# A change to a kernel

A Trainium2 kernel in Tile for eight cores. Each change is traced through the code before it is run; then its result is given, and at the end why.

## The inputs

From the reference program:

~~~python
D_MODEL = 1024
BATCH = 1
SEQ = 512
DEPTH = 1
HEAD_DIM = 64
D_MIX = D_MODEL
SWA_WIDTH = D_MIX // 2
MOBA_WIDTH = D_MIX - SWA_WIDTH
SWA_Q_HEADS = SWA_WIDTH // HEAD_DIM
SWA_KV_HEADS = 2
SWA_KV_WIDTH = SWA_KV_HEADS * HEAD_DIM
MOBA_HEADS = MOBA_WIDTH // HEAD_DIM
N_HEADS_TOTAL = SWA_Q_HEADS + MOBA_HEADS
WINDOW = 128
SWA_BLOCK = 128
MOBA_BLOCK = 256
MOBA_TOPK = 3
MOBA_QCHUNK = 32
NUM_BUCKETS = 32
MAX_DISTANCE = 1024
PLE_DIM = 256
RMS_EPS = 1e-6
IN_SPLITS = (SWA_WIDTH, SWA_KV_WIDTH, SWA_KV_WIDTH, SWA_WIDTH,
             MOBA_WIDTH, MOBA_WIDTH, MOBA_WIDTH, MOBA_WIDTH)
IN_COLS = sum(IN_SPLITS)
kernel_name = "hybrid_swa_sink_moba_t5bias_ple"
_drawn_inputs = setup_float32
def setup_float32(seed: int = 0) -> dict:
    key = jax.random.key(0)
    ks = jax.random.split(key, 12)
    f32 = jnp.float32
    return {
        "x": jax.random.normal(ks[0], (BATCH, SEQ, D_MODEL), f32),
        "p": jax.random.normal(ks[1], (DEPTH, BATCH, SEQ, PLE_DIM), f32),
        "norm_in": 1.0 + 0.02 * jax.random.normal(ks[2], (DEPTH, D_MODEL), f32),
        "w_in": jax.random.normal(ks[3], (DEPTH, D_MODEL, IN_COLS), f32) * D_MODEL ** -0.5,
        "sinks": 0.5 * jax.random.normal(ks[4], (DEPTH, SWA_Q_HEADS), f32),
        "rel_bias": 0.5 * jax.random.normal(ks[5], (NUM_BUCKETS, N_HEADS_TOTAL), f32),
        "w_out": jax.random.normal(ks[6], (DEPTH, D_MIX, D_MODEL), f32) * D_MIX ** -0.5,
        "ple_norm": 1.0 + 0.02 * jax.random.normal(ks[7], (DEPTH, D_MODEL), f32),
        "w_ple_gate": jax.random.normal(ks[8], (DEPTH, D_MODEL, D_MODEL), f32) * D_MODEL ** -0.5,
        "w_ple_proj": jax.random.normal(ks[9], (DEPTH, PLE_DIM, D_MODEL), f32) * (0.5 * PLE_DIM ** -0.5),
        "final_norm": 1.0 + 0.02 * jax.random.normal(ks[10], (D_MODEL,), f32),
    }
def setup_float32(seed=0):
    import zlib
    import numpy as np
    out = dict(_drawn_inputs(seed))
    spreads = {}
    factors = {'norm_in': 8.0,
     'sinks': 54.619,
     'ple_norm': 64.0,
     'final_norm': 8.539,
     'p': 7.411,
     'w_ple_gate': 8.0,
     'w_ple_proj': 7.444}
    for name, (base, spread) in spreads.items():
        noise = np.random.default_rng([zlib.crc32(name.encode()), seed]).standard_normal(out[name].shape)
        drawn = base * np.exp(spread * noise) if base else spread * noise
        out[name] = __import__('jax').numpy.asarray(drawn.astype(out[name].dtype))
    for name, factor in factors.items():
        out[name] = (out[name] * factor).astype(out[name].dtype)
    return out
def setup_inputs():
    return {k: jnp.asarray(v).astype(jnp.bfloat16) for k, v in setup_float32(0).items()}
~~~

## The kernel

This version passes the check below.

~~~python
import math
from contextlib import ExitStack
import numpy as np
import ml_dtypes
import concourse.bass as bass
import concourse.tile as tile
from concourse import mybir
from concourse.kernels.custom_comms.operand import get_peer_info
from concourse.libnrt import PhysicalAddress, logical_to_physical_core_id
F32 = mybir.dt.float32
BF = mybir.dt.bfloat16
F16 = mybir.dt.float16
F32R = mybir.dt.float32r
ALU = mybir.AluOpType
ACTF = mybir.ActivationFunctionType
AX = mybir.AxisListType
GROUPS = [list(range(8))]
NEG = -1.0e30
EPS = 1e-6
MS = 1.0 / 64.0
def input_shard_spec():
    return {}
def _bucket(d):
    n = max(int(d), 0)
    if n < 16:
        return n
    v = np.float32(np.log(np.float32(n) / np.float32(16))) / np.float32(math.log(1024 / 16)) * np.float32(16)
    return min(16 + int(v), 31)
def _onehots():
    oh = np.zeros((33, 1024), np.float32)
    for y in range(640):
        d = 511 - y
        if d >= 0:
            oh[_bucket(d), y] = 1.0
        else:
            oh[32, y] = NEG
    for y in range(384):
        d = 255 - y
        if 0 <= d < 128:
            oh[_bucket(d), 640 + y] = 1.0
        else:
            oh[32, 640 + y] = NEG
    return oh.astype(ml_dtypes.bfloat16)
def kernel(tc, ins, outs):
    nc = tc.nc
    x = ins["x"][0]
    p = ins["p"][0][0]
    w_in = ins["w_in"][0]
    w_out = ins["w_out"][0]
    w_gate = ins["w_ple_gate"][0]
    w_proj = ins["w_ple_proj"][0]
    out = outs[0][0]
    oh_d = nc.inline_tensor(_onehots(), "bias_onehot")
    rv_d = nc.dram_tensor("rv_scratch", [1024], BF)
    engs = {mybir.EngineType.PE, mybir.EngineType.Activation, mybir.EngineType.DVE,
            mybir.EngineType.Pool, mybir.EngineType.SP}
    with (
        tc.sbuf_pool(name="sb", bufs=1) as sb,
        tc.sbuf_pool(name="att", bufs=1) as att,
        tc.psum_pool(name="ps", bufs=1) as ps,
        tc.manual_schedule(engines=engs),
        ExitStack() as stack,
    ):
        def bank(i, shape, dt, name):
            return ps.tile(shape, dt, name=name, tag="b%d" % i)
        def warm(b_, n_, w=512):
            w_ = bank(b_, [128, 512], F32, "wrm")
            for _ in range(n_):
                nc.tensor.matmul(w_[:, 0:w], zt[:, 0:128], zt[:, 0:w], start=True, stop=True)
        def hold(dma, after):
            tc.add_manual_dep(dma.ins, after.ins.name, mybir.DependencyInfo(mybir.DependencyClass.Sync, mybir.DependencyReason.DATA), reason="keep the DMA engines free for the exchange")
        tab = sb.tile([33, 16], BF, name="tab")
        nc.vector.memset(tab[:], 1.0)
        zt = sb.tile([128, 512], BF, name="zt")
        nc.vector.memset(zt[:], 0.0)
        tl = sb.tile([128, 1], F32, name="tl")
        nc.scalar.activation(tl[:], zt[:, 0:1], ACTF.Exp)
        nc.scalar.dma_start(out=tab[0:32, :], in_=ins["rel_bias"][:, :])
        oh = sb.tile([33, 1024], BF, name="oh")
        nc.scalar.dma_start(out=oh[:], in_=oh_d[:, :])
        cst = sb.tile([128, 256], BF, name="cst")
        nc.gpsimd.memset(cst[:], 1.0)
        nc.gpsimd.affine_select(out=cst[:, 0:128], in_=cst[:, 0:128], compare_op=ALU.is_equal, fill=0.0, base=0, pattern=[[-1, 128]], channel_multiplier=1)
        gg = sb.tile([16, 128], BF, name="gg")
        nc.gpsimd.dma_start(out=gg[0:8, :], in_=ins["norm_in"][0].rearrange("(k p) -> k p", p=128))
        nc.gpsimd.dma_start(out=gg[8:16, :], in_=ins["ple_norm"][0].rearrange("(k p) -> k p", p=128))
        xs = sb.tile([128, 4, 1024], BF, name="xs")
        for t in range(4):
            nc.sync.dma_start(out=xs[:, t, :], in_=x[t * 128:(t + 1) * 128, :])
        pid = nc.sync.partition_id()
        warm(7, 6)
        ident = cst[:, 0:128]
        anti = cst[:, 128:256]
        pidg = nc.gpsimd.partition_id()
        tc2 = sb.tile([33, 2], BF, name="tc2")
        nc.gpsimd.tensor_copy(out=tc2[:].rearrange("p (s o) -> p s o", o=1),
                              in_=tab[:].rearrange("p (s h) -> p s h", s=2)[:, :, bass.ds(pidg, 1)])
        id32 = sb.tile([128, 128], F32, name="id32")
        nc.gpsimd.tensor_copy(out=id32[:], in_=ident)
        id16 = sb.tile([128, 128], F16, name="id16")
        nc.gpsimd.tensor_copy(out=id16[:], in_=ident)
        nc.gpsimd.affine_select(out=anti, in_=anti, compare_op=ALU.is_equal, fill=0.0, base=-127, pattern=[[1, 128]], channel_multiplier=1)
        mhalf = sb.tile([128, 4], F32, name="mhalf")
        nc.gpsimd.memset(mhalf[:], -0.5)
        sel = sb.tile([4, 4, 128], F32R, name="sel")
        nc.gpsimd.tensor_copy(out=sel[:], in_=ident[0:4, 0:4].unsqueeze(2).broadcast_to([4, 4, 128]))
        idm = sb.tile([128, 32], BF, name="idm")
        nc.gpsimd.tensor_scalar(out=idm[:], in0=cst[:, bass.ds((pidg % 4) * 32, 32)], scalar1=MS, scalar2=None, op0=ALU.mult)
        sink = sb.tile([128, 8], BF, name="sink")
        nc.gpsimd.dma_start(out=sink[:], in_=ins["sinks"][0:1, :].broadcast_to([128, 8]))
        mA = [sb.tile([128, 8, 32], F16, name="mA%d" % c) for c in range(2)]
        ev = [sb.tile([128, 2, 1024], BF, name="ev%d" % c) for c in range(2)]
        cc = stack.enter_context(tc.collective(replica_groups=GROUPS, shared_outs=[t[:] for t in mA + ev], sems=7))
        W = sb.tile([128, 8, 8, 64], BF, name="W")
        SEG = [(0, 1), (1280, 1), (512, 4), (1792, 1), (768, 1), (2816, 1), (640, 4), (2304, 1)]
        def load_w(s):
            o, dv = SEG[s]
            h = pid if dv == 1 else pid // 4
            nc.sync.dma_start(
                out=W[:, :, s, :],
                in_=w_in[:, o:o + 512 // dv].rearrange("(k p) c -> p k c", p=128)[:, :, bass.ds(h * 64, 64)],
            )
        TB = sb.tile([128, 512], BF, name="TB")
        TS = sb.tile([128, 256], BF, name="TS")
        BB = sb.tile([128, 512], BF, name="BB")
        BS = sb.tile([128, 256], BF, name="BS")
        za = [sb.tile([128, 257], F32, name="za%d" % i) for i in range(4)]
        nsk = sb.tile([128, 1], F32, name="nsk")
        rvc = sb.tile([128, 8], F32, name="rvc")
        rv = sb.tile([8, 128], BF, name="rv")
        wo = sb.tile([128, 8, 1024], BF, name="wo")
        wg = sb.tile([128, 8, 1024], BF, name="wg")
        wp = sb.tile([128, 2, 1024], BF, name="wp")
        pm = sb.tile([32, 2, 256], BF, name="pm")
        fn = sb.tile([128, 256], BF, name="fn")
        xm = sb.tile([128, 2, 1024], BF, name="xm")
        gn = sb.tile([128, 256], BF, name="gn")
        xg = sb.tile([128, 8, 512], F16, name="xg")
        ss = sb.tile([128, 5], F32, name="ss")
        sqj = sb.tile([128, 1024], BF, name="sqj")
        sqj2 = sb.tile([128, 1024], BF, name="sqj2")
        rm = sb.tile([128, 4], F32, name="rm")
        r1 = sb.tile([128, 4], F32, name="r1")
        rh = sb.tile([128, 4], F32, name="rh")
        rg = sb.tile([128, 4], F32, name="rg")
        rT = sb.tile([4, 128], F32R, name="rT")
        rbc = sb.tile([128, 512], F32, name="rbc")
        gf = sb.tile([128, 16], F32, name="gf")
        xt = [bank(k, [128, 2, 512], BF, "xt%d" % k) for k in range(4)]
        def xpose(t, ks=range(8)):
            for k in ks:
                nc.tensor.transpose(xt[k // 2][:, k % 2, t * 128:(t + 1) * 128], xs[:, t, k * 128:(k + 1) * 128], ident)
        def sq_act(t, c0, c1, o):
            nc.scalar.activation(sqj[:, c0:c1], xs[:, t, c0:c1], ACTF.Square, accum_out=ss[:, o:o + 1])
        def sq_dve(t, c0, c1, o):
            nc.vector.scalar_tensor_tensor(
                out=sqj2[:, c0:c1], in0=xs[:, t, c0:c1], scalar=1.0, in1=xs[:, t, c0:c1],
                op0=ALU.mult, op1=ALU.mult, accum_out=ss[:, o:o + 1])
        xpose(0)
        sq_dve(0, 0, 1024, 0)
        sq_act(1, 0, 1024, 1)
        rvp = bank(6, [128, 8], F32, "rvp")
        for j in range(8):
            h = 1 if j < 5 else 0
            nc.tensor.matmul(rvp[:, j:j + 1], oh[:, j * 128:(j + 1) * 128], tc2[:, h:h + 1], start=(j == 0), stop=True, skip_group_check=True)
        gps = bank(4, [128, 16], BF, "gps")
        nc.tensor.transpose(gps[:], gg[:], ident[0:16, 0:16])
        nc.vector.tensor_copy(out=rvc[:], in_=rvp[:])
        nc.vector.tensor_copy(out=gf[:], in_=gps[:])
        xpose(1, range(0, 4))
        rvt = bank(5, [8, 128], F32, "rvt")
        nc.tensor.transpose(rvt[:], rvc[:], id32[:])
        nc.vector.tensor_copy(out=rv[:], in_=rvt[:])
        xpose(1, range(4, 8))
        xpose(2)
        sq_act(2, 0, 1024, 2)
        xpose(3)
        sq_dve(3, 0, 512, 3)
        sq_act(3, 512, 1024, 4)
        warm(7, 3)
        KO = [0, 2, 1, 3, 4, 6, 5, 7]
        for n_, k in enumerate(KO):
            src = xt[k // 2][:, k % 2, :]
            if k in (0, 1, 6):
                nc.scalar.activation(xg[:, k, :], src, ACTF.Copy, scale=gf[:, k:k + 1])
            else:
                nc.vector.tensor_scalar(out=xg[:, k, :], in0=src, scalar1=gf[:, k:k + 1], scalar2=None, op0=ALU.mult)
            if n_ == 1:
                nc.vector.tensor_tensor(out=ss[:, 3:4], in0=ss[:, 3:4], in1=ss[:, 4:5], op=ALU.add)
                nc.vector.tensor_scalar(out=rm[:], in0=ss[:, 0:4], scalar1=1.0 / 1024, scalar2=EPS, op0=ALU.mult, op1=ALU.add)
                nc.gpsimd.tensor_tensor(out=r1[:], in0=rm[:], in1=mhalf[:], op=ALU.pow)
                nc.gpsimd.tensor_scalar(out=nsk[:], in0=sink[:, bass.ds(pidg, 1)], scalar1=-1.0, scalar2=None, op0=ALU.mult)
                for i in range(4):
                    nc.gpsimd.tensor_copy(out=za[i][:, 256:257], in_=nsk[:])
        for s in range(4):
            load_w(s)
        nc.sync.dma_start(out=rv_d[:].rearrange("(a b) -> a b", a=8), in_=rv[:])
        load_w(4)
        rva = rv_d[:]
        load_w(5)
        nc.sync.dma_start(out=TB[:], in_=bass.AP(rva.tensor, 0, [[1, 128], [1, 512]]))
        nc.sync.dma_start(out=TS[:], in_=bass.AP(rva.tensor, 640, [[1, 128], [1, 256]]))
        for s in range(6, 8):
            load_w(s)
        big = []
        for k in range(0, 8, 2):
            for h in range(2):
                big.append(nc.sync.dma_start(
                    out=wo[h * 64:(h + 1) * 64, k:k + 2],
                    in_=w_out[h * 512 + k * 64:h * 512 + (k + 2) * 64, :].rearrange("(s p) n -> p s n", p=64),
                ))
        for dst, src, kn in ((wg, w_gate, 8), (wp, w_proj, 2)):
            for k in range(kn):
                for h in range(2):
                    big.append(nc.sync.dma_start(out=dst[:, k, h * 512:(h + 1) * 512], in_=src[k * 128:(k + 1) * 128, h * 512:(h + 1) * 512]))
        for n in range(4, len(big)):
            hold(big[n], big[n - (4 if n < 8 else 6)])
        qT = sb.tile([128, 512], F16, name="qT")
        kT = sb.tile([128, 512], F16, name="kT")
        qps = bank(7, [128, 512], F32, "qps")
        kps = [bank(5, [128, 256], F32, "kps0"), bank(6, [128, 256], F32, "kps1")]
        rbp = bank(0, [128, 512], F32, "rbp")
        for k in KO:
            nc.tensor.matmul(qps[:], W[:, k, 0:2, :].rearrange("p a b -> p (a b)"), xg[:, k, :], start=(k == KO[0]), stop=(k == KO[-1]))
            if k == KO[-3]:
                rtp = bank(4, [4, 128], F32, "rtp")
                nc.tensor.transpose(rtp[:], r1[:], id32[:])
        nc.vector.tensor_copy(out=rT[:], in_=rtp[:])
        def k_proj(c, ks):
            for k in ks:
                nc.tensor.matmul(kps[c][:], W[:, k, 2:4, :].rearrange("p a b -> p (a b)"), xg[:, k, c * 256:(c + 1) * 256], start=(k == KO[0]), stop=(k == KO[-1]))
        k_proj(0, KO[:2])
        for t in range(4):
            nc.tensor.matmul(rbp[:, t * 128:(t + 1) * 128], sel[:, t, :], rT[:], start=True, stop=True)
        k_proj(0, KO[2:])
        bsp = bank(4, [128, 256], F32, "bsp")
        nc.tensor.matmul(bsp[:], anti, TS[:], start=True, stop=True)
        bbp = bank(1, [128, 512], F32, "bbp")
        nc.tensor.matmul(bbp[:], anti, TB[:], start=True, stop=True)
        for c in range(2):
            nc.scalar.copy(rbc[:, c * 256:(c + 1) * 256], rbp[:, c * 256:(c + 1) * 256])
        nc.scalar.activation(BS[:], bsp[:], ACTF.Copy, scale=-1.0)
        nc.scalar.activation(BB[:], bbp[:], ACTF.Copy, scale=-1.0)
        nc.vector.tensor_scalar(out=rh[:], in0=r1[:], scalar1=0.5 * MS, scalar2=None, op0=ALU.mult)
        nc.vector.tensor_scalar(out=rg[:], in0=r1[:], scalar1=0.5, scalar2=None, op0=ALU.mult)
        f1 = sb.tile([128, 32], F32, name="f1")
        fold = sb.tile([128, 4, 32], F32, name="fold")
        nc.vector.tensor_reduce(f1[:], ident.rearrange("p (b m) -> p m b", m=32), axis=AX.X, op=ALU.add)
        nc.gpsimd.dma_start(out=pm[:], in_=p.rearrange("(c n) f -> n c f", c=2)[bass.ds(pidg * 32, 32)])
        for t_, v_ in ((gn, ins["ple_norm"][0]), (fn, ins["final_norm"])):
            for q in range(4):
                nc.gpsimd.dma_start(out=t_[q * 32:(q + 1) * 32, :], in_=v_[q * 256:(q + 1) * 256].unsqueeze(0).broadcast_to([32, 256]))
        for c in range(2):
            nc.gpsimd.tensor_copy(out=xm[:, c:c + 1, :], in_=xs[:, bass.ds(pidg // 4 + 2 * c, 1), :])
        nc.gpsimd.tensor_copy(out=fold[:], in_=f1[:].unsqueeze(1).broadcast_to([128, 4, 32]))
        def evac_q(c):
            cs = slice(c * 256, (c + 1) * 256)
            nc.vector.scalar_tensor_tensor(out=qT[:, cs], in0=qps[:, cs], scalar=-0.125, in1=rbc[:, cs], op0=ALU.mult, op1=ALU.mult)
        def evac_k(c):
            cs = slice(c * 256, (c + 1) * 256)
            nc.vector.tensor_tensor(out=kT[:, cs], in0=kps[c][:], in1=rbc[:, cs], op=ALU.mult)
        v = sb.tile([128, 4, 128], F16, name="v")
        th = sb.tile([128, 4, 128], F32, name="th")
        sg = sb.tile([128, 4, 128], F32, name="sg")
        vgp = {}
        def proj(c, s, tl_=(0, 1)):
            if 0 in tl_:
                vgp[c, s] = bank(3 if (c, s) == (1, 4) else s // 2 - 2, [128, 2, 128], F32, "vg%d%d" % (c, s))
            for t in tl_:
                for k in range(8):
                    nc.tensor.matmul(
                        vgp[c, s][:, t, :], xg[:, k, (2 * c + t) * 128:(2 * c + t + 1) * 128],
                        W[:, k, s:s + 2, :].rearrange("p a b -> p (a b)"),
                        start=(k == 0 and t == 0), stop=(k == 7), skip_group_check=True,
                    )
        def half(c):
            return slice(2 * c, 2 * c + 2)
        def v_evac(c):
            nc.vector.tensor_tensor(out=v[:, half(c)], in0=vgp[c, 6][:], in1=rh[:, half(c)].unsqueeze(2).broadcast_to([128, 2, 128]), op=ALU.mult)
        def g_tanh(c):
            for t in range(2):
                nc.scalar.activation(th[:, 2 * c + t], vgp[c, 4][:, t, :], ACTF.Tanh, scale=rg[:, 2 * c + t:2 * c + t + 1])
        def g_silu(c):
            nc.vector.scalar_tensor_tensor(out=sg[:, half(c)], in0=th[:, half(c)], scalar=1.0, in1=vgp[c, 4][:], op0=ALU.add, op1=ALU.mult)
        mixT = [sb.tile([128, 256], F16, name="mixT%d" % c) for c in range(2)]
        st = {}
        def lo_(i):
            return 0 if i else 128
        def scores(i):
            n = 128 * (i + 1)
            lo = lo_(i)
            Sa = bank(2 + 2 * (i % 2), [128, 256], F32, "Sa%d" % i)
            Sb = bank(3 + 2 * (i % 2), [128, 512], F32, "Sb%d" % i)
            nc.tensor.matmul(Sa[:, lo:256], qT[0:64, i * 128:(i + 1) * 128], kT[0:64, 128 * (i - 1) + lo:128 * (i + 1)], start=True, stop=True)
            nc.tensor.matmul(Sb[:, 0:n], qT[64:128, i * 128:(i + 1) * 128], kT[64:128, 0:n], start=True, stop=True)
            st[i] = dict(Sa=Sa, Sb=Sb)
            st[i]["nm"] = att.tile([128, 2], F32, name="nm%d" % i)
            st[i]["sums"] = att.tile([128, 2], F32, name="sums%d" % i)
        def max_a(i):
            lo = lo_(i)
            nc.vector.tensor_tensor_reduce(out=za[i][:, lo:256], in0=st[i]["Sa"][:, lo:256], in1=BS[:, lo:256],
                                           scale=1.0, scalar=nsk[:], op0=ALU.add, op1=ALU.min, accum_out=st[i]["nm"][:, 0:1])
        def max_b(i):
            n = 128 * (i + 1)
            st[i]["zb"] = att.tile([128, 512], F32, name="zb%d" % i)
            nc.vector.tensor_tensor_reduce(out=st[i]["zb"][:, 0:n], in0=st[i]["Sb"][:, 0:n], in1=BB[:, 512 - n:512],
                                           scale=1.0, scalar=3.0e38, op0=ALU.add, op1=ALU.min, accum_out=st[i]["nm"][:, 1:2])
        def exp_a(i):
            d, lo = st[i], lo_(i)
            d["Pa"] = att.tile([128, 257], F16, name="Pa%d" % i)
            nc.scalar.activation(d["Pa"][:, lo:257], za[i][:, lo:257], ACTF.Exp, bias=d["nm"][:, 0:1], scale=-1.0, accum_out=d["sums"][:, 0:1])
        def exp_b(i):
            d, n = st[i], 128 * (i + 1)
            d["Pb"] = att.tile([128, 512], F16, name="Pb%d" % i)
            nc.scalar.activation(d["Pb"][:, 0:n], d["zb"][:, 0:n], ACTF.Exp, bias=d["nm"][:, 1:2], scale=-1.0, accum_out=d["sums"][:, 1:2])
        def ptrans(i):
            d = st[i]
            j0 = 0 if i else 1
            PT = bank((6, 7, 2, 4)[i], [128, 6, 128], F16, "PT%d" % i)
            d["PT"] = PT
            if i == 3:
                d["PT2"] = bank(5, [128, 3, 128], F16, "PTx")
            for j in range(j0, 2):
                nc.tensor.transpose(PT[:, j, :], d["Pa"][:, j * 128:(j + 1) * 128], id16[:])
            for j in range(i + 1):
                o = d["PT2"][:, j - 1, :] if i == 3 and j > 0 else PT[:, 2 + j, :]
                nc.tensor.transpose(o, d["Pb"][:, j * 128:(j + 1) * 128], id16[:])
        def pt_copy(i, act=False):
            d = st[i]
            j0, PT = (0 if i else 1), d["PT"]
            d["PTs"] = att.tile([128, 6, 128], F16, name="PTs%d" % i)
            if i == 3:
                nc.scalar.copy(d["PTs"][:, 0:3, :], PT[:, 0:3, :])
                nc.vector.tensor_copy(out=d["PTs"][:, 3:6, :], in_=d["PT2"][:])
            elif act:
                nc.scalar.copy(d["PTs"][:, j0:3 + i, :], PT[:, j0:3 + i, :])
            else:
                nc.vector.tensor_copy(out=d["PTs"][:, j0:3 + i, :], in_=PT[:, j0:3 + i, :])
        def recip(i):
            d = st[i]
            d["rs"] = att.tile([128, 2], F32, name="rs%d" % i)
            nc.vector.reciprocal(out=d["rs"][:], in_=d["sums"][:])
        def scale_r(i):
            st[i]["rq"] = att.tile([128, 2], F32, name="rq%d" % i)
            nc.gpsimd.tensor_tensor(out=st[i]["rq"][:], in0=st[i]["rs"][:], in1=r1[:, i:i + 1].broadcast_to([128, 2]), op=ALU.mult)
        def scale_gate(i, eng=nc.gpsimd):
            c = i // 2
            if i % 2 == 0:
                st["sgr", c] = att.tile([128, 4, 64], F32, name="sgr%d" % c)
            h = 2 * (i % 2)
            eng.tensor_tensor(
                out=st["sgr", c][:, h:h + 2, :], in0=sg[:, i, :].rearrange("p (s d) -> p s d", s=2),
                in1=st[i]["rq"][:].unsqueeze(2).broadcast_to([128, 2, 64]), op=ALU.mult)
        def pv(i):
            d, c = st[i], i // 2
            PTs = d["PTs"]
            j0 = 0 if i else 1
            if i % 2 == 0:
                st["O", c] = bank(6 + c, [128, 4, 64], F32, "O%d" % c)
            O = st["O", c]
            h = 2 * (i % 2)
            for j in range(j0, 2):
                nc.tensor.matmul(O[:, h, :], PTs[:, j, :], v[:, i - 1 + j, 0:64], start=(j == j0), stop=(j == 1), skip_group_check=True)
            for j in range(i + 1):
                nc.tensor.matmul(O[:, h + 1, :], PTs[:, 2 + j, :], v[:, j, 64:128], start=(j == 0), stop=(j == i), skip_group_check=True)
        def mix_(c):
            st["mix", c] = att.tile([128, 256], F16, name="mix%d" % c)
            nc.vector.tensor_tensor(out=st["mix", c][:].rearrange("p (s d) -> p s d", s=4), in0=st["O", c][:], in1=st["sgr", c][:], op=ALU.mult)
        def mtrans(c):
            mT = bank(6, [128, 256], F16, "mT%d" % c)
            for i in range(2):
                nc.tensor.transpose(mT[:, i * 128:(i + 1) * 128], st["mix", c][:, i * 128:(i + 1) * 128], id16[:])
            if c == 0:
                nc.scalar.copy(mixT[c][:], mT[:])
            else:
                nc.vector.tensor_copy(out=mixT[c][:], in_=mT[:])
        yb = [sb.tile([128, 256], BF, name="yb%d" % c) for c in range(2)]
        pmT = sb.tile([128, 2, 2, 32], BF, name="pmT")
        s2 = {}
        def ple_t():
            pT2 = bank(2, [128, 2, 2, 32], BF, "pT2")
            for c in range(2):
                for k in range(2):
                    nc.tensor.transpose(pT2[:, c, k, :], pm[:, c, k * 128:(k + 1) * 128], ident[0:32, 0:32])
            nc.vector.tensor_copy(out=pmT[:], in_=pT2[:])
        def ple_mm(c):
            s2["pp", c] = bank(2 + c, [128, 256], F32, "pp%d" % c)
            for k in range(2):
                for q in range(4):
                    nc.tensor.matmul(s2["pp", c][q * 32:(q + 1) * 32, :], pmT[:, c, k, :], wp[:, k, q * 256:(q + 1) * 256],
                                     start=(k == 0), stop=(k == 1))
        def out_x(c):
            px = bank(4 + c, [128, 256], F32, "px%d" % c)
            for q in range(4):
                nc.tensor.matmul(px[q * 32:(q + 1) * 32, :], idm[:], xm[:, c, q * 256:(q + 1) * 256], start=True, stop=False)
            s2[c] = dict(px=px)
        def out_mm(c):
            px = s2[c]["px"]
            for s in range(8):
                for q in range(4):
                    nc.tensor.matmul(px[q * 32:(q + 1) * 32, :], mA[c][:, s, :], wo[:, s, q * 256:(q + 1) * 256], start=False, stop=(s == 7))
        def out_ev(c):
            px = s2[c]["px"]
            x1h = att.tile([128, 256], F16, name="x1h%d" % c)
            nc.vector.tensor_tensor(out=x1h[:], in0=px[:], in1=gn[:], op=ALU.mult)
            sq2 = att.tile([128, 2], F32, name="sq2%d" % c)
            junk = att.tile([128, 256], BF, name="junk%d" % c)
            nc.scalar.activation(junk[:], px[:], ACTF.Square, accum_out=sq2[:, 0:1])
            s2[c].update(sq2=sq2, junk=junk, x1h=x1h)
        def norm_t(c):
            d = s2[c]
            x1p = bank(3, [128, 2, 128], F16, "x1p%d" % c)
            for j in range(2):
                nc.tensor.transpose(x1p[:, j, :], d["x1h"][:, j * 128:(j + 1) * 128], id16[:])
            d["x1T"] = att.tile([128, 2, 4, 32], F16, name="x1T%d" % c)
            nc.vector.tensor_copy(out=d["x1T"][:], in_=x1p[:].rearrange("p j (q r) -> p j q r", q=4))
        def norm_r(c):
            d = s2[c]
            fp = bank(c, [128, 1], F32, "fpa%d" % c)
            nc.tensor.matmul(fp[:], fold[:].rearrange("p a b -> p (a b)"), d["sq2"][:, 0:1], start=True, stop=True)
            rm2 = att.tile([128, 1], F32, name="rm2%d" % c)
            nc.vector.tensor_scalar(out=rm2[:], in0=fp[:], scalar1=4.0 / 1024, scalar2=EPS / 1024, op0=ALU.mult, op1=ALU.add)
            d["r2"] = att.tile([128, 1], F32, name="r2%d" % c)
            nc.gpsimd.tensor_tensor(out=d["r2"][:], in0=rm2[:], in1=mhalf[:, 0:1], op=ALU.pow)
        def gate(c, ks):
            d = s2[c]
            if ks[0] == 0:
                d["pg"] = bank(6 + c, [128, 256], F32, "pg%d" % c)
            for k in ks:
                for q in range(4):
                    nc.tensor.matmul(d["pg"][q * 32:(q + 1) * 32, :], d["x1T"][:, k % 2, k // 2, :], wg[:, k, q * 256:(q + 1) * 256], start=(k == 0), stop=(k == 7))
        def gate_tanh(c):
            d = s2[c]
            d["tg"] = att.tile([128, 256], F32, name="tg%d" % c)
            nc.scalar.activation(d["tg"][:], d["pg"][:], ACTF.Tanh, scale=d["r2"][:])
        def fin_u(c):
            d = s2[c]
            d["u"] = att.tile([128, 256], F32, name="u%d" % c)
            nc.vector.scalar_tensor_tensor(out=d["u"][:], in0=d["tg"][:], scalar=1.0, in1=s2["pp", c][:], op0=ALU.add, op1=ALU.mult)
        def fin_y(c):
            d = s2[c]
            d["y"] = att.tile([128, 256], F32, name="y%d" % c)
            nc.vector.scalar_tensor_tensor(out=d["y"][:], in0=d["u"][:], scalar=0.5 * MS, in1=d["px"][:], op0=ALU.mult, op1=ALU.add)
            nc.scalar.activation(d["junk"][:], d["y"][:], ACTF.Square, accum_out=d["sq2"][:, 1:2])
        def fin_f(c, eng):
            d = s2[c]
            d["yf"] = att.tile([128, 256], F32, name="yf%d" % c)
            eng.tensor_tensor(out=d["yf"][:], in0=d["y"][:], in1=fn[:], op=ALU.mult)
        def fin_r(c):
            d = s2[c]
            fq = bank(c, [128, 1], F32, "fpb%d" % c)
            nc.tensor.matmul(fq[:], fold[:].rearrange("p a b -> p (a b)"), d["sq2"][:, 1:2], start=True, stop=True)
            rm3 = att.tile([128, 1], F32, name="rm3%d" % c)
            nc.vector.tensor_scalar(out=rm3[:], in0=fq[:], scalar1=4.0 / 4096, scalar2=EPS / 4096, op0=ALU.mult, op1=ALU.add)
            d["r3"] = att.tile([128, 1], F32, name="r3%d" % c)
            nc.gpsimd.tensor_tensor(out=d["r3"][:], in0=rm3[:], in1=mhalf[:, 0:1], op=ALU.pow)
        def fin_o(c):
            d = s2[c]
            nc.vector.tensor_scalar(out=yb[c][:], in0=d["yf"][:], scalar1=d["r3"][:], scalar2=None, op0=ALU.mult)
        def place(arm, r):
            lg = arm.logical - arm.logical % 8 + r
            return PhysicalAddress.from_phys(logical_to_physical_core_id(lg, arm.node_id_4), node_id=arm.node_id_4)
        def link(arm, r):
            return get_peer_info(place(arm, r), place(arm, 0))
        def to_root(arm, cc, c):
            r = arm.logical % 8
            to = link(arm, r)
            sem = cc.sems[2 + 2 * c + r // 4].sem
            row = r % 4 * 32
            cc.remote_dma_fused([bass.RemoteDMATransfer(dma_engine_mask=to.peer_dma_mask, pieces=[
                ([bass.Src(yb[c][q * 32:(q + 1) * 32, :])],
                 [bass.Dst(ev[c][row:row + 32, r // 4, q * 256:(q + 1) * 256], rid=to.peer_routing_id, pnc=to.peer_pid, write_sem=sem)])
                for q in range(4)])], local_sem=cc.sems[6])
        def engines(arm, r):
            return bin(link(arm, r).peer_dma_mask).count("1")
        ov = out.rearrange("(c h r) f -> c h r f", c=2, h=2)
        evac_q(0)
        evac_k(0)
        scores(0)
        scores(1)
        k_proj(1, KO)
        for i in range(2):
            max_a(i)
            exp_a(i)
            max_b(i)
            exp_b(i)
        evac_q(1)
        evac_k(1)
        proj(0, 4)
        g_tanh(0)
        proj(0, 6)
        ptrans(0)
        pt_copy(0)
        scores(2)
        max_a(2)
        exp_a(2)
        ptrans(1)
        v_evac(0)
        max_b(2)
        exp_b(2)
        scores(3)
        max_a(3)
        exp_a(3)
        max_b(3)
        exp_b(3)
        pt_copy(1)
        proj(1, 6)
        recip(0)
        recip(1)
        scale_r(0)
        scale_r(1)
        g_silu(0)
        scale_gate(0)
        scale_gate(1)
        proj(1, 4)
        g_tanh(1)
        ptrans(2)
        recip(2)
        scale_r(2)
        v_evac(1)
        pv(0)
        pv(1)
        pt_copy(2, act=True)
        recip(3)
        scale_r(3)
        ptrans(3)
        g_silu(1)
        scale_gate(2)
        pt_copy(3)
        mix_(0)
        scale_gate(3, nc.vector)
        pv(2)
        pv(3)
        mtrans(0)
        cc.remote_dma_broadcast_einops(mA[0][:], mixT[0][:], remote_sem=cc.sems[0], rearrange="R p (S t) -> S p R t")
        mix_(1)
        ple_t()
        mtrans(1)
        cc.remote_dma_broadcast_einops(mA[1][:], mixT[1][:], remote_sem=cc.sems[1], rearrange="R p (S t) -> S p R t")
        out_x(0)
        out_x(1)
        cc.wait_inc(cc.sems[0], 16, acquire=[mA[0][:]])
        out_mm(0)
        out_ev(0)
        cc.wait_inc(cc.sems[1], 16, acquire=[mA[1][:]])
        out_mm(1)
        norm_t(0)
        out_ev(1)
        norm_r(0)
        gate(0, range(3))
        norm_t(1)
        gate(0, range(3, 8))
        gate_tanh(0)
        norm_r(1)
        ple_mm(0)
        gate(1, range(8))
        gate_tanh(1)
        ple_mm(1)
        fin_u(0)
        fin_y(0)
        fin_u(1)
        fin_y(1)
        fin_f(0, nc.gpsimd)
        fin_r(0)
        fin_f(1, nc.vector)
        fin_o(0)
        for arm in tc.SwitchCoreId([mybir.EngineType.Pool], n=256):
            to_root(arm, cc, 0)
        fin_r(1)
        fin_o(1)
        for arm in tc.SwitchCoreId([mybir.EngineType.Pool, mybir.EngineType.SP, mybir.EngineType.Activation], n=256):
            to_root(arm, cc, 1)
            if arm.logical % 8 == 0:
                for c in range(2):
                    for h in range(2):
                        cc.wait_inc(cc.sems[2 + 2 * c + h], sum(engines(arm, h * 4 + r) for r in range(4)), acquire=[ev[c][:, h, :]])
                        (nc.sync, nc.scalar)[h].dma_start(out=ov[c][h], in_=ev[c][:, h, :])
            cc.wait_inc(cc.sems[6], 2 * engines(arm, arm.logical % 8), acquire_for_writing=[yb[0][:], yb[1][:]], block_collective=True)
~~~

## The check

Each version is built for the chip and then run in the instruction-level simulator with its race detector on. The run must end, and the outputs must be finite and agree with the reference within bounds. A version can fail by a data race, a semaphore race, a deadlock, NaN or inf, wrong values, a read of memory that it has not written, or a refusal by the build. The simulator fills memory that was never written with NaN and refuses most reads of bytes that still belong to an earlier tile. Tile gives a tile its slot at its first write; tiles of one tag take their slots in the order in which the code first writes them, while other ready work may be reordered; a deadlock over slots is found when the kernel is built. The race detector takes semaphore waits and drains, with what follows from them, as order. Queue order serves between TensorE's matmuls and transposes, except in the row-tile case below; on another engine it does not order a compute instruction's write after an earlier compute instruction's read, whatever the distance. It also counts as data races, when nothing orders them, two engines on one PSUM bank and 32-partition quadrant, reads included; two matmuls from different row tiles of one tiling mode into one bank and quadrant; and two Pool instructions in which different Q7 cores both read or both write the same 16 partitions, the cores being counted from each operand's start partition. A wait on an engine's compute instruction covers its earlier compute instructions. Most reads of SBUF or PSUM bytes last written under another tensor's name are refused, padding included.

## Change 1, to the kernel above

~~~diff
--- before.py
+++ after.py
@@ -132,9 +132,12 @@
         wg = sb.tile([128, 8, 1024], BF, name="wg")
         wp = sb.tile([128, 2, 1024], BF, name="wp")
         pm = sb.tile([32, 2, 256], BF, name="pm")
-        fn = sb.tile([128, 256], BF, name="fn")
+        gfr = sb.tile([4, 2, 256], BF, name="gfr")
+        sel4 = sb.tile([4, 4, 32], BF, name="sel4")
+        gfn = sb.tile([128, 2, 256], BF, name="gfn")
+        gn = gfn[:, 0, :]
+        fn = gfn[:, 1, :]
         xm = sb.tile([128, 2, 1024], BF, name="xm")
-        gn = sb.tile([128, 256], BF, name="gn")
         xg = sb.tile([128, 8, 512], F16, name="xg")
         ss = sb.tile([128, 5], F32, name="ss")
         sqj = sb.tile([128, 1024], BF, name="sqj")
@@ -197,11 +200,11 @@
         nc.sync.dma_start(out=rv_d[:].rearrange("(a b) -> a b", a=8), in_=rv[:])
         load_w(4)
         rva = rv_d[:]
-        load_w(5)
+        for s in range(5, 7):
+            load_w(s)
+        nc.sync.dma_start(out=TS[:], in_=bass.AP(rva.tensor, 640, [[1, 128], [1, 256]]))
         nc.sync.dma_start(out=TB[:], in_=bass.AP(rva.tensor, 0, [[1, 128], [1, 512]]))
-        nc.sync.dma_start(out=TS[:], in_=bass.AP(rva.tensor, 640, [[1, 128], [1, 256]]))
-        for s in range(6, 8):
-            load_w(s)
+        load_w(7)
         big = []
         for k in range(0, 8, 2):
             for h in range(2):
@@ -247,9 +250,9 @@
         fold = sb.tile([128, 4, 32], F32, name="fold")
         nc.vector.tensor_reduce(f1[:], ident.rearrange("p (b m) -> p m b", m=32), axis=AX.X, op=ALU.add)
         nc.gpsimd.dma_start(out=pm[:], in_=p.rearrange("(c n) f -> n c f", c=2)[bass.ds(pidg * 32, 32)])
-        for t_, v_ in ((gn, ins["ple_norm"][0]), (fn, ins["final_norm"])):
-            for q in range(4):
-                nc.gpsimd.dma_start(out=t_[q * 32:(q + 1) * 32, :], in_=v_[q * 256:(q + 1) * 256].unsqueeze(0).broadcast_to([32, 256]))
+        nc.gpsimd.tensor_copy(out=sel4[:], in_=ident[0:4, 0:4].unsqueeze(2).broadcast_to([4, 4, 32]))
+        for t_, v_ in ((0, ins["ple_norm"][0]), (1, ins["final_norm"])):
+            nc.gpsimd.dma_start(out=gfr[:, t_, :], in_=v_.rearrange("(q f) -> q f", q=4))
         for c in range(2):
             nc.gpsimd.tensor_copy(out=xm[:, c:c + 1, :], in_=xs[:, bass.ds(pidg // 4 + 2 * c, 1), :])
         nc.gpsimd.tensor_copy(out=fold[:], in_=f1[:].unsqueeze(1).broadcast_to([128, 4, 32]))
@@ -265,7 +268,7 @@
         vgp = {}
         def proj(c, s, tl_=(0, 1)):
             if 0 in tl_:
-                vgp[c, s] = bank(3 if (c, s) == (1, 4) else s // 2 - 2, [128, 2, 128], F32, "vg%d%d" % (c, s))
+                vgp[c, s] = bank({(0, 4): 0, (0, 6): 1, (1, 6): 7, (1, 4): 3}[c, s], [128, 2, 128], F32, "vg%d%d" % (c, s))
             for t in tl_:
                 for k in range(8):
                     nc.tensor.matmul(
@@ -316,8 +319,9 @@
         def ptrans(i):
             d = st[i]
             j0 = 0 if i else 1
-            PT = bank((6, 7, 2, 4)[i], [128, 6, 128], F16, "PT%d" % i)
-            d["PT"] = PT
+            if i == 0:
+                st["PT01"] = bank(6, [128, 8, 128], F16, "PT01")
+            PT = d["PT"] = st["PT01"][:, 3:7, :] if i == 1 else st["PT01"] if i == 0 else bank(2 * i - 2, [128, 6, 128], F16, "PT%d" % i)
             if i == 3:
                 d["PT2"] = bank(5, [128, 3, 128], F16, "PTx")
             for j in range(j0, 2):
@@ -325,6 +329,11 @@
             for j in range(i + 1):
                 o = d["PT2"][:, j - 1, :] if i == 3 and j > 0 else PT[:, 2 + j, :]
                 nc.tensor.transpose(o, d["Pb"][:, j * 128:(j + 1) * 128], id16[:])
+        def pt_copy01():
+            d = att.tile([128, 8, 128], F16, name="PTs01")
+            nc.vector.tensor_copy(out=d[:, 1:7, :], in_=st["PT01"][:, 1:7, :])
+            st[0]["PTs"] = d
+            st[1]["PTs"] = d[:, 3:7, :]
         def pt_copy(i, act=False):
             d = st[i]
             j0, PT = (0 if i else 1), d["PT"]
@@ -356,7 +365,7 @@
             PTs = d["PTs"]
             j0 = 0 if i else 1
             if i % 2 == 0:
-                st["O", c] = bank(6 + c, [128, 4, 64], F32, "O%d" % c)
+                st["O", c] = bank((6, 1)[c], [128, 4, 64], F32, "O%d" % c)
             O = st["O", c]
             h = 2 * (i % 2)
             for j in range(j0, 2):
@@ -367,7 +376,7 @@
             st["mix", c] = att.tile([128, 256], F16, name="mix%d" % c)
             nc.vector.tensor_tensor(out=st["mix", c][:].rearrange("p (s d) -> p s d", s=4), in0=st["O", c][:], in1=st["sgr", c][:], op=ALU.mult)
         def mtrans(c):
-            mT = bank(6, [128, 256], F16, "mT%d" % c)
+            mT = bank((0, 2)[c], [128, 256], F16, "mT%d" % c)
             for i in range(2):
                 nc.tensor.transpose(mT[:, i * 128:(i + 1) * 128], st["mix", c][:, i * 128:(i + 1) * 128], id16[:])
             if c == 0:
@@ -378,7 +387,7 @@
         pmT = sb.tile([128, 2, 2, 32], BF, name="pmT")
         s2 = {}
         def ple_t():
-            pT2 = bank(2, [128, 2, 2, 32], BF, "pT2")
+            pT2 = bank(7, [128, 2, 2, 32], BF, "pT2")
             for c in range(2):
                 for k in range(2):
                     nc.tensor.transpose(pT2[:, c, k, :], pm[:, c, k * 128:(k + 1) * 128], ident[0:32, 0:32])
@@ -402,7 +411,7 @@
         def out_ev(c):
             px = s2[c]["px"]
             x1h = att.tile([128, 256], F16, name="x1h%d" % c)
-            nc.vector.tensor_tensor(out=x1h[:], in0=px[:], in1=gn[:], op=ALU.mult)
+            nc.vector.tensor_tensor(out=x1h[:], in0=px[:], in1=gn, op=ALU.mult)
             sq2 = att.tile([128, 2], F32, name="sq2%d" % c)
             junk = att.tile([128, 256], BF, name="junk%d" % c)
             nc.scalar.activation(junk[:], px[:], ACTF.Square, accum_out=sq2[:, 0:1])
@@ -445,7 +454,7 @@
         def fin_f(c, eng):
             d = s2[c]
             d["yf"] = att.tile([128, 256], F32, name="yf%d" % c)
-            eng.tensor_tensor(out=d["yf"][:], in0=d["y"][:], in1=fn[:], op=ALU.mult)
+            eng.tensor_tensor(out=d["yf"][:], in0=d["y"][:], in1=fn, op=ALU.mult)
         def fin_r(c):
             d = s2[c]
             fq = bank(c, [128, 1], F32, "fpb%d" % c)
@@ -487,56 +496,58 @@
         evac_q(1)
         evac_k(1)
         proj(0, 4)
-        g_tanh(0)
-        proj(0, 6)
-        ptrans(0)
-        pt_copy(0)
         scores(2)
         max_a(2)
+        g_tanh(0)
         exp_a(2)
-        ptrans(1)
-        v_evac(0)
         max_b(2)
         exp_b(2)
         scores(3)
         max_a(3)
         exp_a(3)
-        max_b(3)
-        exp_b(3)
-        pt_copy(1)
-        proj(1, 6)
         recip(0)
         recip(1)
         scale_r(0)
         scale_r(1)
+        max_b(3)
+        exp_b(3)
+        ptrans(0)
+        ptrans(1)
+        proj(0, 6)
+        proj(1, 6)
+        pt_copy01()
+        v_evac(0)
         g_silu(0)
         scale_gate(0)
         scale_gate(1)
         proj(1, 4)
         g_tanh(1)
+        v_evac(1)
         ptrans(2)
         recip(2)
         scale_r(2)
-        v_evac(1)
         pv(0)
         pv(1)
         pt_copy(2, act=True)
         recip(3)
         scale_r(3)
         ptrans(3)
+        mix_(0)
         g_silu(1)
         scale_gate(2)
         pt_copy(3)
-        mix_(0)
         scale_gate(3, nc.vector)
+        mtrans(0)
+        cc.remote_dma_broadcast_einops(mA[0][:], mixT[0][:], remote_sem=cc.sems[0], rearrange="R p (S t) -> S p R t")
+        gfp = bank(3, [128, 2, 256], F32, "gfp")
+        nc.tensor.matmul(gfp[:], sel4[:].rearrange("p a b -> p (a b)"), gfr[:], start=True, stop=True)
         pv(2)
         pv(3)
-        mtrans(0)
-        cc.remote_dma_broadcast_einops(mA[0][:], mixT[0][:], remote_sem=cc.sems[0], rearrange="R p (S t) -> S p R t")
+        ple_t()
         mix_(1)
-        ple_t()
         mtrans(1)
         cc.remote_dma_broadcast_einops(mA[1][:], mixT[1][:], remote_sem=cc.sems[1], rearrange="R p (S t) -> S p R t")
+        nc.scalar.copy(gfn[:], gfp[:])
         out_x(0)
         out_x(1)
         cc.wait_inc(cc.sems[0], 16, acquire=[mA[0][:]])
~~~

### Trace

1. Hunks, in order.
   - Tiles: `fn` and `gn` become slices of one `gfn` [128,2,256]; `gfr` [4,2,256] and `sel4` [4,4,32] are new.
   - Sync queue: loads go W4, W5, W6, TS, TB, W7.
   - Pool: eight broadcast DMAs become a `sel4` copy and two DMAs into `gfr`.
   - `proj` banks: (0,4) 0, (0,6) 1, (1,6) 7, (1,4) 3.
   - `ptrans` 0 and 1 share `PT01` in bank 6; `pt_copy01` is new.
   - `O1` goes to bank 1, `mT0` to 0, `mT1` to 2, `pT2` to 7.
   - `in1=gn` and `in1=fn` lose their `[:]`.
   - The main sequence is reordered; a `gfp` matmul (bank 3) and an ACT copy into `gfn` are added.

2. Are the new gain values right? `gfr[:, t_, :]` takes `v_.rearrange("(q f) -> q f", q=4)`, so gfr[q,t,f] = v[256q+f]. `sel4` copies `ident[0:4, 0:4]` broadcast over 32, so sel4[k,q,r] is 1 where k = q. The matmul contracts over 4 partitions: gfp[32q+r, t, f] = gfr[q,t,f]. First row, q=0: v[f]. Row 70, q=2: v[512+f]. Row 127, q=3: v[768+f]. The removed DMAs gave the same layout. One bf16 value times 1 plus zeros is exact in fp32, and casting it back to bf16 loses nothing. t=0 is `ple_norm` and is `gn`; t=1 is `final_norm` and is `fn`. The values match.

3. Is that matmul legal? The operands are bf16 in SBUF, K=4 and M=128. The output is 2×256 fp32 = 2048 bytes, exactly one bank, which the Trainium skill's PSUM page gives as the limit for one matmul. `start=True` clears bank 3's bits in all four quadrants, which matters only if a group is open there. `vg14` finished in `proj(1, 4)`, and its last reader, `g_silu(1)`, is written before `gfp`. The evacuation `nc.scalar.copy(gfn[:], gfp[:])` reads PSUM on ACT and writes SBUF, which is allowed.

4. Who writes `gfn` before `out_ev(0)` reads `gn`? Only that ACT copy, and it is written before `out_x(0)`. Both `gn` and `fn` are access patterns on the `gfn` tile, so the DVE read in `out_ev` and the Pool and DVE reads in `fin_f` carry a dependency on the copy. The slices are taken before the first write. That is harmless, since a slice is symbolic and the slot comes at the write. All 512 columns and 128 partitions are written.

5. Pool neighbours: the `sel4` copy reads and writes partitions 0-3, both from start partition 0, hence core 0 only. `ident` was written from start partition 0 as well, so no second core touches those 16 partitions. The `gfr` DMAs fill disjoint columns, and the matmul depends on both.

6. `PT01`: 8×128 fp16 = 2048 bytes, one bank. Trip i=0 has j0=1: `PT[:, 1, :]`, then `PT[:, 2, :]`. Trip i=1 uses `PT01[:, 3:7, :]`: j=0,1 give slots 3,4, and 2+j gives 5,6. Written slots are 1 to 6; slots 0 and 7 stay unwritten. Does the copy touch them? `d[:, 1:7, :]` from `[:, 1:7, :]` reads exactly slots 1 to 6. The conditional is lazy, so the last `bank(...)` runs only for i=2 (bank 2) and i=3 (bank 4).

7. Readers of the joint copy: `pv(0)` takes PTs[:,1] with v[:,0] and PTs[:,2]. `pv(1)` takes the slice 3:7: slots 3,4 with v[:,0], v[:,1] and 5,6 with v[:,0], v[:,1]. Each pairs the right key block. Each transpose fills 128 unit-step fp16 elements, an even run on a 4-byte boundary, so every pair is an aligned word.

8. Bank lifetimes, in written order, each with the old tile's last reader.
   - b0: `rbp` (`rbc` copies), `vg04` (`g_silu(0)`), `mT0` (ACT copy), `fpa0`.
   - b1: `bbp` (`BB`), `vg06` (`v_evac(0)`), `O1` (`mix_(1)`), `fpa1`.
   - b2: `Sa0` (`max_a(0)`), `Sa2` (`max_a(2)`), `PT2` (`pt_copy(2)`), `mT1` (DVE copy), `pp0`.
   - b3: `Sb0`, `Sb2` (`max_b(2)`), `vg14` (`g_silu(1)`), `gfp` (ACT copy), `x1p0`, `x1p1`, `pp1`.
   - b4: `Sa1`, `Sa3` (`max_a(3)`), `PT3` (ACT copy), `px0`.
   - b5: `Sb1`, `Sb3` (`max_b(3)`), `PTx` (DVE copy), `px1`.
   - b6: `kps1` (`evac_k(1)`), `PT01` (`pt_copy01`), `O0` (`mix_(0)`), `pg0`.
   - b7: `qps` (`evac_q(1)`), `vg16` (`v_evac(1)`), `pT2` (`pmT` copy), `pg1`.

   In every case the old reader is written before the next tile's first write. With every engine in written order, each dependency points backwards, so no slot cycle forms.

9. Could two engines meet in one bank? `vg04` is read by ACT in `g_tanh(0)` and by DVE in `g_silu(0)`, but the latter needs `th`. `vg14` goes the same way. `PT01` has one reader, after all transposes. `gfp` is read by ACT alone. Row tiles: `gfp` (K=4) follows K=128 matmuls in bank 3 with `g_silu(1)` between, and `pT2` (K=32) follows `vg16` with `v_evac(1)` between. No conflict shows.

10. Accumulation flags: `proj` starts only at t=0, k=0; that clears the whole bank, so t=1 overwrites first. `proj(0,6)` and `proj(1,6)` lie in banks 1 and 7 and cannot clear each other. In `O1`, each column group ends before the next `start`; cleared bits leave data alone.

11. Moved instructions, by operand. `recip(0)` and `recip(1)` come after both exps of their block, and `scale_r` after `recip`. `scale_gate(0)` comes after `g_silu(0)` and `rq`. `pv(0)` and `pv(1)` need v half 0 (`v_evac(0)`) and `PTs01`, both earlier. `pv(2)` and `pv(3)` need v half 1 (`v_evac(1)`), `pt_copy(2)` and `pt_copy(3)`, all earlier. `mix_(0)` follows `pv(1)` and `scale_gate(1)`; `mix_(1)` follows `pv(3)` and `scale_gate(3, nc.vector)`.

12. Sync queue: TS reads elements 640 to 1022 and TB 0 to 638 of `rv_d`, both inside the 1024 written by the earlier store. The DMA page says two DMAs of one queue are not ordered, so each read must be issued behind a wait on the store. The overlap is direct for both, whichever is first; how it is tracked is the builder's part, and swapping the reads removes no dependency. W slices remain disjoint.

13. Collective: both broadcasts keep their semaphores, and the waits of 16 are unchanged. The first broadcast now precedes `pv(2)`, and its source `mixT[0]` is complete from `mtrans(0)`. Nothing rewrites `mixT[0]`. SBUF growth is about 256 bytes net; no sum is needed.

14. Weighing: no fault was met. The riskiest new access is the joint `PT01` read, closed by `[:, 1:7, :]` covering only written slots; next is `gfn`, closed by the ACT copy before `out_x(0)`. Residual doubt lies in the raw `rv_d` reads and builder details. The forecast is a pass.

Verdict before the run: it passes the check (chance of passing: 88 in 100).

### Result

The version passed the check.

## Why change 1 passed

A near version read memory that it had not written, or went out of bounds:

~~~text
concourse.bass_interp.WorkerFailure: Worker process crashed during simulation: 1 (exit code 1), 2 (exit code 1), 3 (exit code 1), 4 (exit code 1), 5 (exit code 1), 6 (exit code 1), 7 (exit code 1), 8 (exit code 1)
Worker 1 raised RuntimeError: Attempt to read data for psum tensor PT01_453 (id: 26) accessed memory that's potentially conflicting with
- kps1_309 (line 65, id: 12)
(The other workers' errors are in this exception's `raised`, and on stderr.)
~~~

From that version to this one:

~~~diff
--- before.py
+++ after.py
@@ -322,5 +322,5 @@
             if i == 0:
                 st["PT01"] = bank(6, [128, 8, 128], F16, "PT01")
-            PT = d["PT"] = st["PT01"][:, 4:8, :] if i == 1 else st["PT01"] if i == 0 else bank(2 * i - 2, [128, 6, 128], F16, "PT%d" % i)
+            PT = d["PT"] = st["PT01"][:, 3:7, :] if i == 1 else st["PT01"] if i == 0 else bank(2 * i - 2, [128, 6, 128], F16, "PT%d" % i)
             if i == 3:
                 d["PT2"] = bank(5, [128, 3, 128], F16, "PTx")
@@ -332,7 +332,7 @@
         def pt_copy01():
             d = att.tile([128, 8, 128], F16, name="PTs01")
-            nc.vector.tensor_copy(out=d[:, 1:8, :], in_=st["PT01"][:, 1:8, :])
+            nc.vector.tensor_copy(out=d[:, 1:7, :], in_=st["PT01"][:, 1:7, :])
             st[0]["PTs"] = d
-            st[1]["PTs"] = d[:, 4:8, :]
+            st[1]["PTs"] = d[:, 3:7, :]
         def pt_copy(i, act=False):
             d = st[i]
~~~

The joint copy out of `PT01` was the easiest place to break. In both versions block 0 writes slots 1 and 2 (`j0` is 1, then `PT[:, 2, :]`). Here block 1 goes through `st["PT01"][:, 3:7, :]` and writes slots 3, 4, 5 and 6. The copy `in_=st["PT01"][:, 1:7, :]` therefore reads six slots, all written by the transposes, and `d[:, 3:7, :]` gives `pv(1)` the same offsets.

The near version put block 1 at `4:8`, so slots 4 to 7 were written and slot 3 was not, while its copy read `1:8`. A slot is 128 fp16, 256 bytes, so slot 3 is bytes 768 to 1023 of bank 6. The earlier `kps1`, 256 fp32 or 1024 bytes in tag `b6`, covers bytes 0 to 1023 of the bank, so slot 3 is its last quarter. The message names both `PT01_453` and `kps1_309`; that slot 3 is the place follows from the code.

The deciding rule, from the check and the message, is that most reads of bytes last written under another tensor's name are refused, the joint copy's among them. In the kernel before the change, `PT[:, j0:3 + i, :]` read only slots that its own block had written.

On a chip. No chip run of this version is shown, and a pass in the simulator leaves that open.

The trace in hindsight. The forecast was right. Step 6 decided it: it ran both blocks and found "Written slots are 1 to 6", then matched that to the copy's range. Step 7 confirmed the consumers' offsets. 

The 256 bytes of net SBUF growth in step 13 recount correctly: 1280 for the gain tiles, less 1024 for the joint copy's one tile in place of two. Step 8 starts some bank lists late, omitting for instance `bsp` and `kps0`. Step 12 left the tracking of the `rv_d` reads to the builder; the pass settles that doubt for the simulator.

To carry over. When two blocks' transposes are packed into one PSUM tile and copied out together, list the slots that each block really writes, leaving out a skipped first one, and check that the copied range has no gap between them.
